# A change to a kernel

A Trainium2 kernel in raw Bass. Each change is traced through the code before it is run; then its result is given, and at the end why.

## The inputs

From the reference program:

~~~python
D_MODEL = 1024
BATCH = 1
SEQ = 1024
DEPTH = 2
N_MIXERS = 2
EXPAND = 2
D_INNER = EXPAND * D_MODEL
POOL_WINDOWS = (2, 4, 8, 16)
N_POOL_GROUPS = len(POOL_WINDOWS)
POOL_GROUP_DIM = D_INNER // N_POOL_GROUPS
SB_HEADS = 16
SB_QK_DIM = 64
SB_V_DIM = D_INNER // SB_HEADS
SB_QK_WIDTH = SB_HEADS * SB_QK_DIM
Q_BLOCK = 128
RMS_EPS = 1e-6
N_POOL_LAYERS = (DEPTH + 1) // 2
N_SB_LAYERS = DEPTH // 2
DEPTH_2 = 1
CHUNK = 64
N_MIXERS_2 = 3
N_LAYERS_A = len(range(0, DEPTH_2, N_MIXERS_2))
N_LAYERS_B = len(range(1, DEPTH_2, N_MIXERS_2))
N_LAYERS_C = len(range(2, DEPTH_2, N_MIXERS_2))
D_FF = 4 * D_MODEL
CONV_W = 4
GDN_DK = 128
GDN_DV = 128
GDN_HEADS = D_MODEL // GDN_DK
GDN_QK = GDN_HEADS * GDN_DK
GDN_V = GDN_HEADS * GDN_DV
GDN_CONV_CH = 2 * GDN_QK + GDN_V
GDN_IN = GDN_CONV_CH + GDN_V + 2 * GDN_HEADS
S5_GROUP = 16
S5_GROUPS = D_MODEL // S5_GROUP
S5_STATE = 64
M2_INNER = 2 * D_MODEL
M2_HEAD_DIM = 64
M2_HEADS = M2_INNER // M2_HEAD_DIM
M2_GROUPS = 8
def setup_inputs(seed=0):
    out = dict(first_inputs(seed))
    for name, value in second_inputs(seed + 1).items():
        if name != "x":
            out[name + "_2"] = value
    return out
def setup_inputs(seed=0):
    import zlib
    import numpy as np
    out = dict(_drawn_inputs(seed))
    spreads = {}
    factors = {'pool_scale': 4.441,
     'norm_mix_g_2': 3.075,
     'norm_mlp_g_2': 11.326,
     'gdn_o_norm_g_2': 17.82,
     'final_norm_g_2': 7.672}
    for name, (base, spread) in spreads.items():
        noise = np.random.default_rng([zlib.crc32(name.encode()), seed]).standard_normal(out[name].shape)
        drawn = base * np.exp(spread * noise) if base else spread * noise
        out[name] = __import__('jax').numpy.asarray(drawn.astype(out[name].dtype))
    for name, factor in factors.items():
        out[name] = (out[name] * factor).astype(out[name].dtype)
    return out
~~~

## The kernel

This version passes the check below. Parts that the changes do not touch are left out, as marked.

~~~python
import concourse.bass as bass
from concourse import mybir
from concourse.alu_op_type import AluOpType as ALU
from contextlib import ExitStack, contextmanager
import numpy as np
F32, F32R = mybir.dt.float32, mybir.dt.float32r
ACT = mybir.ActivationFunctionType
P = 128
S, D, DI = 1024, 1024, 2048
HALF = 512
KC, TT = D // P, S // P
GROUPS, WINDOWS = 4, (2, 4, 8, 16)
PAD = max(WINDOWS)
EPS = 1e-6
class Tally:
    def __init__(self, start=0):
        self.base, self.n, self.turn, self.per = start, 0, None, 0
# ... lines 18 to 25 left out
    def fixed(self):
# ... lines 27 to 37 left out
        tally.base, tally.n, tally.turn, tally.per = tally.base + per * count, 0, None, 0
SB_HEADS, SB_QK = 16, 64
HEADS, TAPS, LEVELS = 8, 4, 7
LEVEL0, BLK = 4, 16
LN_EXP = 'natural_log_exp_and_others'
def build(nc, t, out):
    ctx = ExitStack()
    with ctx:
# ... lines 46 to 165 left out
        y_g = place("delta_mixed", [P, HEADS, S])
        kT, qT, qn, k_next = (place(n, [P, S]) for n in ("k_conv", "q_or_v_conv", "q_normed", "k_normed_next"))
        square_q, square_k = qn, k_next
        qn, k_next = (x[:, :].rearrange("p (c n) -> p c n", n=P) for x in (qn, k_next))
        vT = qT
        xc = place("conv_in", [P, TAPS - 1 + S])
# ... lines 172 to 178 left out
        Gn, bn, glast, kdec_s, cd_s, eg_s = (place(n, [P, HEADS, TT]) for n in
# ... lines 180 to 190 left out
        conv_w = place("conv_taps", [P, TAPS, 3 * HEADS])
# ... lines 192 to 198 left out
        g_dram = nc.dram_tensor("log_decay_dram", (HEADS, S), F32).ap()
# ... lines 200 to 226 left out
        PRE = {n: i + 1 for i, n in enumerate(["ones", "zeros", "ab0", "ab1", "ax", "cl", "sp", "decay", "g", "G", "Gn", "bn", "gl", "dl", "neg"])}
        PRA = {n: i + 1 for i, n in enumerate(["alog", "exp", "ln", "beta", "kdec", "cd", "eg"])}
# ... lines 229 to 231 left out
        conv_done, mean_rounded = sem("conv_done"), sem("mean_rounded")
# ... lines 233 to 243 left out
        row_landed, silu_in, silu_done, conv_step = sem("row_landed"), sem("silu_in"), sem("silu_done"), sem("conv_step")
        pre_pe, pre_dve, pre_act, pre_pool, g_saved = sem("pre_products"), sem("pre_vector"), sem("pre_scalar"), sem("pre_pool"), sem("g_saved")
# ... lines 246 to 280 left out
            def did(self, name, ins):
                kind = 0 if (self.mine, 0) in EVENTS and name in EVENTS[self.mine, 0][1] else 1
                s, names = EVENTS[self.mine, kind]
                assert names[self.next[kind] % len(names)] == name, (name, names[self.next[kind] % len(names)])
                self.next[kind] += 1
                ins.then_inc(s, 1)
# ... lines 287 to 325 left out
        OUT_ADDED = {y[:2]: n + 1 for n, y in enumerate((g, j, c) for g, j, x in OUT for c in {"t2": (12, 21), "t3": (22,)}.get(x, ()))}
        OUT_OWN, OUT_NEXT = {0: "t3", 2: "t1", 4: "b21", 6: "t4", 8: "b22", 28: "t4", 30: "b22"}, {18: "b11", 20: "t2", 22: "t3", 24: "t1", 26: "b21"}
        OUT_BEGUN = 5
        OUT_CLOSE = (4, 0, 5, 1, 6, 2, 7, 3)
        N_OUT, N_OUT_TAKEN, N_OUT_COPIED, N_OUT_SUMS, N_OUT_ADDED, N_OUT_LANDED = len(OUT), len(OUT_TAKEN), len(OUT_COPIED), len(OUT_SUMS), 24, 4 * 64
        BASE_PRODUCT, BASE_TAKEN, BASE_COPIED, BASE_SUMS = (OUT_STAGES * x for x in (N_OUT, N_OUT_TAKEN, N_OUT_COPIED, N_OUT_SUMS))
        BASE_ADDED, BASE_LANDED, BASE_BLOCK, BASE_BLOCK_LANDED = (OUT_STAGES * x for x in (N_OUT_ADDED, N_OUT_LANDED, 14, 32))
        UP_PRODUCTS = BASE_PRODUCT + 7 * UP_PAIRS
        UP_ALL_TAKEN, UP_ALL_COPIED, UP_ALL_SUMS = BASE_TAKEN + UP_PAIRS * len(UP_TAKEN), BASE_COPIED + UP_PAIRS, BASE_SUMS + 4 * UP_PAIRS
        OUT_LAST, OUT_AT_ROW_SUM = MIX_AT[1, 3, "b11"], MIX_AT[1, 3, "t1"] + 1
        assert max(OUT_ADDED.values()) == N_OUT_ADDED
        def out_final(c):
            return OUT_TAKEN[1, c % 4, "t4" if c >= 4 else "b22"]
        def out_bank(j, x):
            return 4 * (j % 2) + DOWN_BANK[x]
        def out_landed(g, j):
            return 64 * (2 * g + j // 2 + 1)
        def out_ring(n, q):
            return (q + 3 * n) % 7
        def out_raw(n, g, j):
            return out_first_raw if (n, g, j) == (1, 0, 0) else down_raw[j % 2]
        def out_sum(n, g, j):
            return out_first_sum if n == 1 and g == 0 and j < 2 else out_row_sum
        def down_source(j, x, row_sum=row_sum, from_raw=None):
            first, second = from_raw or down_raw[j % 2]
            lower, upper = slice(0, HALF), slice(HALF, 2 * HALF)
            return {"b11": first[:, lower], "t2": first[:, lower], "t3": second[:, lower], "t1": row_sum[j % 2][:, :],
                    "b21": first[:, upper], "t4": second[:, upper], "b22": first[:, upper]}[x]
# ... lines 354 to 365 stand in the diff
            if hop < OUT_AT:
                return [(f, hop - OUT_FIRST) for f in range(2) if hop >= OUT_FIRST]
            return [(2 + x // OUT_K, x % OUT_K) for x in range(6 * OUT_K) if OUT_AT + x * OUT_HOPS // (6 * OUT_K) == hop]
        def out_taken_at(f):
            return OUT_AT - 1 + f if f < 2 else OUT_AT + (OUT_K * (f - 2) + OUT_K - 1) * OUT_HOPS // (6 * OUT_K) + 1
        CHUNK_ORDER = (4, 0, 1, 2, 3, 5, 6, 7)
        NS = 12
        LATE = {2: ((1, 0, 2), (1, 2, 4)), 3: ((1, 4, 6), (1, 6, 8)), 4: ((2, 0, 2), (2, 2, 4)), 5: ((2, 4, 6), (2, 6, 8)),
                6: (None, (3, 0, 1)), 7: ((3, 1, 2), (3, 2, 3)), 8: ((3, 3, 4), (3, 4, 5)), 9: (None, (3, 5, 6)), 10: ((3, 6, 7), (3, 7, 8)),
                11: ((4, 0, 1), (4, 1, 2))}
        LAST = {0: ((4, 2, 3), (4, 3, 4)), 1: (None, (4, 4, 5)), 2: ((4, 5, 6), (4, 6, 8)), 3: ((5, 0, 1), (5, 1, 2)),
                4: ((5, 2, 3), (5, 3, 4)), 5: (None, (5, 4, 5)), 6: ((5, 5, 6), (5, 6, 7)), 7: ((5, 7, 8), None)}
        GATE_SPLIT = 9
        V1_STAGED, GATE_TAKEN, GATE_SIGMOID, GATE_PRODUCT, O_TAKEN = 11, (3, 8), (4, 9), (5, 9), 8
        def step_of(n):
            k, c = n % NS // 4, n % 4
            return k, c, HALF if k == 2 else c * P + P, (0, 1, 1)[k], (0, 1, 0)[k]
        H2 = SB_HEADS // 2 - 1
        N_CONST_DMA = 5
        x_nat = t["x"].rearrange("b (t p) d -> p (b t) d", p=P)
        def rows(w):
            return w.rearrange("a (k p) n -> p (a k) n", p=P)
        w_in0, w_out0 = rows(t["pool_w_in"]), rows(t["pool_w_out"])
        w_grp = t["pool_w"].rearrange("a g (k p) n -> p (a g k) n", p=P)
        w_in1, w_out1 = rows(t["sb_w_in"]), rows(t["sb_w_out"])
        out_rows = out.rearrange("b (c p) d -> p (b c) d", p=P)
        w_in2, w_out2 = rows(t["gdn_w_in_2"]), rows(t["gdn_w_out_2"])
        w_up, w_down = rows(t["mlp_w1_2"]), rows(t["mlp_w2_2"])
        block = ctx.enter_context(nc.Block())
        @block.sync
        def _(sp):
# ... lines 397 to 402 left out
            def load(src, k, asked=None):
                slot = tile.fixed % 2
# ... lines 405 to 414 left out
            def delta_const(i):
                if i < TAPS:
                    vec2(conv_w[:, i, :], t["gdn_conv_w_2"][0, i].rearrange("(k p) -> p k", p=P))
                elif i == TAPS:
                    vec2(o_gain[:, :], t["gdn_o_norm_g_2"].rearrange("a p -> p a"))
                elif i == TAPS + 1:
                    vec2(head_par[:, 0:1], t["gdn_a_log_2"].rearrange("a p -> p a"))
                elif i == TAPS + 2:
# ... lines 423 to 491 left out
            for i in range(TAPS + 3):
# ... lines 493 to 515 left out
            def load_qk(h):
                slot = tile.fixed % 2
# ... lines 518 to 534 left out
            slot = tile.fixed % 2
# ... lines 536 to 603 left out
            slot = tile.fixed % 2
# ... lines 605 to 651 left out
            with turns(sp, HEADS - 2, [(tile, 4), (nbs, 16 * NB), (xbs, 16)]) as e:
# ... lines 653 to 660 left out
            ev.head = HEADS - 2
            next_row(HEADS - 2)
# ... lines 663 to 772 left out
        def _(pool):
# ... lines 774 to 877 left out
            pool.memset(xc[:, 0:TAPS - 1], 0.0).then_inc(conv_in_zeroed, 1)
# ... lines 879 to 935 left out
            with turns(pool, HEADS - 2, [(rw, 16), (nbb, 16), (bst, 29)]) as e:
                ev.head = e
                head()
            ev.head = HEADS - 2
# ... lines 940 to 978 left out
        def _(pe):
# ... lines 980 to 982 left out
            def gemm(kc, cols, rhs, ready=None):
                slot = tile.fixed % 2
                pe.wait_ge(weights_lo, tile.value(3))
                tile.add()
                for m in range(cols):
                    for h in range(2):
                        bank = half.fixed % 4
                        if half.turn is None and half.fixed < 8:
                            bank = (bank + 6 - 4 * (bank > 1))
                            if half.fixed == 6:
# ... lines 993 to 1006 left out
            A = lambda k, c: (A_hi[:, k, c], A_lo[:, k, c])
# ... lines 1008 to 1016 left out
            def first_part(slot, h, k):
                bank, at = 2 * slot + h, k * P
                hi, lo = A(k, slice(h * HALF, h * HALF + HALF))
# ... lines 1020 to 1053 left out
            def group(first=False):
                for c in range(2 * first, 8):
                    gemm(KC, 1, A)
# ... lines 1057 to 1090 left out
            assert half.fixed % 4 == 0
# ... lines 1092 to 1094 left out
            def gemm_part(part_tile, h, k0, k1, rhs, end=KC):
                slot, bank = part_tile % 2, half.fixed % 2
                if k0 == 0:
                    if h == 0:
                        pe.wait_ge(weights_lo, tile.value(3))
                        tile.add()
                    pe.wait_ge(bank_free, half.value(3))
                for k in range(k0, k1):
                    hi, lo = rhs(k, slice(h * HALF, h * HALF + HALF))
                    whi, wlo = w_hi[slot][:, k * P:k * P + P], w_lo[slot][:, k * P:k * P + P]
                    pe.matmul(psum[:, bank, :], whi, hi, start=(k == 0), stop=False)
                    pe.matmul(psum[:, bank, :], whi, lo, start=False, stop=False)
                    last = pe.matmul(psum[:, bank, :], wlo, hi, start=False, stop=(k == end - 1))
                if k1 == end:
                    half.add()
                    last.then_inc(bank_full, 1)
# ... lines 1111 to 1147 left out
            def slots(b, first, end, project=True, last=False, fill=None):
                def part(n, i):
                    if n in fill and fill[n][i]:
                        piece, k0, k1 = fill[n][i]
                        gemm_part(base[0] + piece // 2, piece % 2, k0, k1, A)
                for n in range(first, end):
# ... lines 1154 to 1159 left out
                    if n == 0 and project:
                        base[0] = tile.fixed
# ... lines 1162 to 1164 left out
                    elif project:
                        gemm_part(base[0] + piece // 2, piece % 2, k0, k0 + 2, A)
# ... lines 1167 to 1173 left out
                    elif project:
                        gemm_part(base[0] + piece // 2, piece % 2, k0 + 2, k0 + 4, A)
# ... lines 1176 to 1181 left out
            base = [tile.fixed]
# ... lines 1183 to 1195 left out
            def closing_half(part_tile, n=0):
                slot, bank = part_tile % 2, half.fixed % 2
# ... lines 1198 to 1201 left out
                for i, k in enumerate(OUT_CLOSE):
# ... lines 1203 to 1208 left out
                    hi, lo = A(k, slice(0, HALF))
# ... lines 1210 to 1218 left out
            gemm_part(base[0], 1, 0, KC, A)
            for h in range(2):
                gemm_part(base[0] + 1, h, 0, KC, A)
            for n in range(3):
                logits(n, 0)
            gemm_part(base[0] + 2, 0, 0, KC, A)
            turn_v(0)
            gemm_part(base[0] + 2, 1, 0, KC, A)
            for n in range(2):
                logits(n + 3, 0)
                if n == 0:
                    base[0] = tile.fixed
                gemm_part(base[0], 0, 4 * n, 4 * n + 2, A)
                turn_weights(n)
                gemm_part(base[0], 0, 4 * n + 2, 4 * n + 4, A)
# ... lines 1234 to 1239 left out
            assert half.fixed % 4 == 0
            values(2, 1)
            for q in range(N_OUT):
                out_product(1, q)
                if q == OUT_LAST + 2:
                    pe.wait_ge(product_taken, N_OUT_TAKEN + OUT_TAKEN[1, 2, "b22"])
                    pe.wait_ge(mid_weighted, 2 * KC)
                    mid_means(0).then_inc(mid_summed, 1)
                if q == OUT_LAST + 4:
                    mid_means(1).then_inc(mid_summed, 1)
            Bs = lambda k, c: (B_hi[:, k, c], B_lo[:, k, c])
            def ring_tile():
                base = tile.fixed
                for h in range(2):
                    gemm_part(base, h, 0, KC, A)
            base = [tile.fixed]
            closing_half(base[0], 1)
            mid_means(3).then_inc(mid_mean, 1)
            pe.wait_ge(product_taken, 2 * N_OUT_TAKEN)
            gemm_part(base[0], 1, 0, KC, A)
            ring_tile()
            pe.wait_ge(pre_dve, PRE["G"])
            pe.wait_ge(pre_act, PRA["beta"])
            for c in range(TT):
                pe.transpose(psum[:, 4, c * 8:c * 8 + 8], GT8[:, c, :], ident[0:8, 0:8])
                last = pe.transpose(psum[:, 6, c * 8:c * 8 + 8], abT[32:40, c * P:c * P + P], ident[32:40, 32:40])
            last.then_inc(pre_pe, 1)
            base[0] = tile.fixed
            gemm_part(base[0], 0, 0, KC, A)
# ... lines 1269 to 1275 stand in the diff
                if k == 0:
                    if h == 0:
                        pe.wait_ge(weights_lo, tile.value(3))
                        tile.add()
                    pe.wait_ge(bank_free, half.value(3))
                    half.add()
                hi, lo = A(k, slice(h * HALF, h * HALF + HALF))
                whi, wlo = w_hi[slot][:, k * P:k * P + P], w_lo[slot][:, k * P:k * P + P]
                pe.matmul(psum[:, bank, :], whi, hi, start=(k == 0), stop=False)
                pe.matmul(psum[:, bank, :], whi, lo, start=False, stop=False)
                last = pe.matmul(psum[:, bank, :], wlo, hi, start=False, stop=(k == OUT_K - 1))
                if k == OUT_K - 1:
                    last.then_inc(bank_full, 1)
            def hop(n, kind):
                base = tile_at[0]
                if kind == "last":
                    for f, k in out_triples(n):
                        if f == 0:
                            pe.wait_ge(yg_lo, k + 1)
                        out_part(base + f // 2, f, k)
                    return
                for f, k in triples_first(n) if kind == "first" else triples(n):
                    gemm_part(base + f // 2, f % 2, k, k + 1, A)
            tile_at = [0]
            def turn_all(src, bank):
                for c in range(TT):
                    last = pe.transpose(psum[:, bank + c // 4, (c % 4) * P:(c % 4) * P + P], src(c), ident[:, :])
# ... lines 1303 to 1328 left out
            def out2_tile(between):
                slot = tile.fixed % 2
                pe.wait_ge(weights_lo, tile.value(3))
                tile.add()
                for first, end in ((0, OUT_K), (OUT_K, KC)):
                    for h in range(2):
                        bank = (half.fixed + h) % 4
                        if first == 0:
                            pe.wait_ge(bank_free, half.value(1 + h))
                        for k in range(first, end):
                            if h == 0 and k == OUT_K:
                                pe.wait_ge(yg_lo, KC)
                            hi, lo = A(k, slice(h * HALF, h * HALF + HALF))
                            whi, wlo = w_hi[slot][:, k * P:k * P + P], w_lo[slot][:, k * P:k * P + P]
                            pe.matmul(psum[:, bank, :], whi, hi, start=(k == 0), stop=False)
                            pe.matmul(psum[:, bank, :], whi, lo, start=False, stop=False)
                            last = pe.matmul(psum[:, bank, :], wlo, hi, start=False, stop=(k == KC - 1))
                            if h == 0 and k == 5:
                                between()
                        if first:
                            last.then_inc(bank_full, 1)
                half.add(2)
            def head(kind):
                ev.next[0] = 0
                tile_at[0] = tile.fixed
                ev.prep = 1
                at_hop = [0]
                def fill():
                    n = at_hop[0]
                    hop(n, kind)
                    if kind != "last":
                        if n in (7, 9):
                            norm_sum("k", (n - 7) // 2)
                        if n in (12, 14):
                            scores_k((n - 12) // 2)
                        if n in (19, 21):
# ... lines 1365 to 1372 stand in the diff
                for l in range(LEVEL0, LEVELS):
                    if l > LEVEL0:
                        ev.wait("dve", f"X_{l - 1}")
                    w = 1 << l
                    for c in range(TT):
                        last = pe.matmul(psum[:, 4, c * 64:c * 64 + 64].rearrange("p (b w) -> p b w", w=w), NT[:, c, :], even(c, l), start=True, stop=True)
                    ev.did(f"P{l}", last)
                    ev.did(f"T{l - 1}", turn_all(lambda c: X[:, c, :], 6))
                    fill()
                    ev.wait("dve", f"P1_{l}")
                    ev.wait("act", f"XT{l - 1}")
                    for c in range(TT):
                        if l == LEVELS - 1:
                            last = pe.matmul(psum[0:64, 6 + c // 4, (c % 4) * P:(c % 4) * P + P], P1[:, c, :], XT[:, c, :], start=True, stop=True)
                        else:
                            last = pe.matmul(psum[:, 5, c * 64:c * 64 + 64], XT[:, c, :], P1[:, c, :], start=True, stop=True)
                    ev.did(f"Q{l}", last)
                    if l == LEVEL0:
                        pe.wait_ge(silu_done, v_silu[0])
                        ev.now("dve", "kdec")
                        ev.did("turn_v", turn_all(lambda c: vT[:, c * P:c * P + P], 2))
                    fill()
                fill()
                ev.wait("dve", f"X_{LEVELS - 1}")
                ev.wait("act", "vn")
                for c in range(TT):
                    ob = psum[:, 2 + c // 4, (c % 4) * P:(c % 4) * P + P]
                    if c:
# ... lines 1401 to 1411 left out
                        pe.matmul(psum[:, 6, 0:P], kd[:, c, :], vw[:, :], start=True, stop=True)
                    ev.did(f"S{c}", pe.matmul(ob, vw[:, :], QD[:, c, :], start=(c == 0), stop=True, skip_group_check=True))
                    fill()
                def osums():
                    ev.wait("dve", "olo")
                    for h in range(2):
                        hs = slice(h * HALF, h * HALF + HALF)
                        pe.matmul(psum[:, 6 + h, :], mean_r[:, :], square_hi["o"][:, hs], start=True, stop=False)
                        last = pe.matmul(psum[:, 6 + h, :], mean_r[:, :], square_lo["o"][:, hs], start=False, stop=True)
                    ev.did("osums", last)
                if kind == "last":
                    fill()
                    ev.wait("dve", "oT")
                    out2_tile(osums)
                else:
                    ev.wait("dve", "oT")
                    turn_k()
                    fill()
                    scores()
                    fill()
                    osums()
                    fill()
                    fill()
                    ev.wait("act", "oln")
                    assert at_hop[0] == HOPS
            v_silu = [0]
            pe.wait_ge(mean_rounded, 1)
# ... lines 1439 to 1457 stand in the diff
                v_silu[0] = 4 * e + 3
                head("full")
            ev.head = HEADS - 1
            v_silu[0] = 4 * HEADS - 1
            assert half.fixed % 4 == 2
            head("last")
            gemm(1, 4, lambda k, c: A(OUT_K, c))
            for m in range(5, KC):
                gemm(KC, 1, A)
            kp = [0]
            def paced():
                pe.wait_ge(state_lo, st_lo.value(max(CHUNK_ORDER.index(k) for k in range(kp[0] + 1)) + 1))
                kp[0] += 1
            def plain_tile(t):
                slot = tile.fixed % 2
                pe.wait_ge(weights_lo, tile.value(3))
                tile.add()
                for h in (1, 0) if t == 3 else (0, 1):
                    if t < 2:
                        bank = half.fixed % 4
                        pe.wait_ge(bank_free, half.value(1))
                        half.add()
                    else:
                        bank = 4 + 2 * (t - 2) + h
                        pe.wait_ge(norm_act, UP_ROOT)
                    for k in range(KC):
                        if t == h == 0:
# ... lines 1485 to 1607 left out
        def _(act):
# ... lines 1609 to 1611 left out
            def split_weights(done):
                slot = tile.fixed % 2
# ... lines 1614 to 1796 left out
            def split_double(done):
                landed[tile.fixed % 2].add(16)
# ... lines 1799 to 1879 left out
            act.activation(head_par[:, 2:3], head_par[:, 0:1], ACT.Exp).then_inc(pre_act, 1)
# ... lines 1881 to 1894 left out
            act.activation(sp8[:, :], sp8[:, :], ACT.Exp).then_inc(pre_act, 1)
            act.wait_ge(pre_act, PRA["exp"])
            act.activation(sp8[:, :], sp8[:, :], ACT.Ln, bias=1.0).then_inc(pre_act, 1)
            act.activation(abT[32:40, :], abT[32:40, :], ACT.Sigmoid).then_inc(pre_act, 1)
# ... lines 1899 to 1912 left out
            def decays():
                ev.wait("pool", "maskD")
                ev.did("expD", act.activation(Dm[:, :, :], Dm[:, :, :], ACT.Exp))
            def decay_rows():
                ev.did("expG", act.activation(Gb[:, :, :], Gb[:, :, :], ACT.Exp))
            def squares_q():
                act.wait_ge(silu_done, sdn.value())
                ev.did("sqq", act.activation(flat(qn), qT[:, :], ACT.Square))
                ev.did("qhi", act.activation(square_hi["q"][:, :], qT[:, :], ACT.Square))
# ... lines 1922 to 1925 left out
            def norm_roots(which, banks=(7, 7)):
                squares = (qn, k_next)["qk".index(which)]
                for h in range(2):
                    ev.wait("pe", f"{which}_sum{h}")
                    ev.did(f"{which}_ln{h}", act.activation(squares[:, 4 * h:4 * h + 4, :].rearrange("p c n -> p (c n)"), psum[:, banks[h], :], ACT.Ln,
                                                            bias=eps_col[:, 0:1], scale=float(D)))
                ev.wait("act", f"{which}_ln1")
                ev.did(f"{which}_root", act.activation(flat(squares), flat(squares), ACT.Exp, scale=-0.5))
            def round_mixed(k):
                act.activation(A_hi[:, k, :], y_g[:, k, :], ACT.Copy).then_inc(yg_hi, 1)
            def head(kind):
                ev.next[0] = 0
                def fill(n):
# ... lines 1939 to 1962 left out
                    if n == 7:
                        decays()
                    if n == 8:
                        norm_roots("k")
                        decay_rows()
                    if n == 16:
                        silu(qT, True)
                        squares_q()
                        act.preload_act_table_set(LN_EXP)
                    if n == 19:
                        norm_roots("q")
                    if n == 29:
                        silu(vT, True)
                        act.preload_act_table_set(LN_EXP)
                ev.prep = 1
                n = 0
                for l in range(LEVEL0, LEVELS):
                    ev.wait("pe", f"T{l - 1}")
                    ev.did(f"XT{l - 1}", copy3(flat(XT), bl(6)))
                    if l == LEVEL0:
                        ev.wait("pe", "turn_v")
                        ev.did("vn", copy3(flat(vn), bl(2)))
                    fill(n); n += 1
                    fill(n); n += 1
                while n < 30:
                    fill(n); n += 1
                ev.wait("dve", "oT")
                ev.did("osq", act.activation(vn[:, :, :], oT[:, :, :], ACT.Square))
                ev.did("ohi", act.activation(square_hi["o"][:, :], flat(oT), ACT.Square))
                ev.wait("pe", "osums")
                ev.did("oln", act.activation(flat(vn), bl(6), ACT.Ln, bias=eps_col[:, 0:1], scale=float(D // P)))
                ev.wait("act", "oln")
                ev.did("ors", act.activation(flat(vn), flat(vn), ACT.Exp, scale=-0.5))
                if kind == "last":
                    split_weights(halves.value())
                    halves.add(2)
            split_weights(halves.value())
            halves.add(2)
            act.activation(mean_r[:, :], mean_of[:, :], ACT.Copy).then_inc(mean_rounded, 1)
            silu(kT, True)
            act.wait_ge(pre_pe, 1)
# ... lines 2004 to 2016 stand in the diff
            for b in range(1, P // BLK, 2):
                r = slice(b * BLK, b * BLK + BLK)
                act.dma_start(nb_dram[b].rearrange("c r n -> r c n"), NT[r, :, r], allow_slow_non_contiguous=True).then_inc(blocks_saved, 16)
            silu(qT, True)
            squares_q()
            act.preload_act_table_set(LN_EXP)
            norm_roots("q", (7, 6))
            split_weights(halves.value())
            halves.add(2)
            silu(vT, True)
            act.preload_act_table_set(LN_EXP)
            act.wait_ge(inverse_saved, 16)
            for b in range(1, P // BLK, 2):
                r = slice(b * BLK, b * BLK + BLK)
                act.dma_start(X[r, :, r], xb_dram[b].rearrange("c r n -> r c n"), allow_slow_non_contiguous=True).then_inc(x_blocks, 16)
            with turns(act, HEADS - 1, [(tile, 4), (landed[0], 32), (landed[1], 32), (halves, 8), (sl_in, 1), (cd_in, 3), (sdn, 4)]) as e:
                ev.head = e
                head("full")
            ev.head = HEADS - 2
            y2_of_head_6 = ev.at("dve", "y2")
            ev.head = HEADS - 1
            head("last")
            ev.wait("dve", "y2")
            round_mixed(HEADS - 1)
            def next_state(i):
                c = CHUNK_ORDER[i]
                act.wait_ge(mix_chunk, i + 1)
# ... lines 2044 to 2209 left out
        def _(dve):
# ... lines 2211 to 2217 left out
            def split_weights():
                slot = tile.fixed % 2
                dve.wait_ge(weights_hi, tile.add())
                dve.tensor_tensor(w_lo[slot][:, :], raw[slot][:, :], w_hi[slot][:, :].bitcast(F32), ALU.subtract).then_inc(weights_lo, 1)
            def take():
                bank = half.fixed % 4
                if half.turn is None and 4 <= half.fixed < 8:
# ... lines 2225 to 2465 left out
            def take2():
                bank = half.fixed % 2
# ... lines 2468 to 2643 left out
            def did(name, ins):
                pre[0] += 1
                assert PRE[name] == pre[0], name
                ins.then_inc(pre_dve, 1)
            def after(name):
                dve.wait_ge(pre_dve, PRE[name])
            did("ones", dve.memset(reset[:, :, :], 1.0))
            after("ones")
# ... lines 2652 to 2662 left out
            after("ax")
            did("cl", dve.tensor_scalar(sp8[:, :], gT8[:, :], 40.0, None, ALU.min))
            dve.wait_ge(norm_act, nact.add(2))
            def rescale(first, end):
                for k in range(first, end):
                    dve.scalar_tensor_tensor(out=hacc_o[:, k, :], in0=hacc_o[:, k, :], scalar=gains[:, 2, k:k + 1], in1=vn[:, :, :].rearrange("p c n -> p (c n)"),
                                             op0=ALU.mult, op1=ALU.mult).then_inc(rescaled, 1)
            rescale(0, 2)
            dve.wait_ge(pre_act, PRA["ln"])
            did("sp", dve.tensor_tensor(sp8[:, :], sp8[:, :], gT8[:, :], ALU.max))
            did("decay", dve.tensor_scalar(head_par[:, 3:4], head_par[:, 2:3], -1.0, None, ALU.mult))
            after("decay")
            did("g", dve.tensor_scalar(gT8[:, :], sp8[:, :], head_par[:, 3:4], None, ALU.mult))
            after("g")
            did("G", dve.tensor_tensor_scan(GT8[:, :, :].rearrange("h c n -> h (c n)"), reset[:, :, :].rearrange("h c n -> h (c n)"), gT8[:, :], 0.0, ALU.mult, ALU.add))
            cst = Tally()
            def evac(h):
                src = take2()
                dve.tensor_tensor(xc[:, TAPS - 1 + h * HALF:TAPS - 1 + (h + 1) * HALF], src, inv[:, h * HALF:(h + 1) * HALF], ALU.mult).then_inc(bank_free, 1)
            def tap(dst, i, which, done=conv_done):
                w = conv_w[:, i, which]
                if i == 0:
                    dve.wait_ge(bank_free, half.value(4))
                    dve.tensor_scalar(dst[:, :], xc[:, 0:S], w, None, ALU.mult).then_inc(conv_step, 1)
                else:
                    dve.wait_ge(conv_step, cst.value())
                    ins = dve.scalar_tensor_tensor(out=dst[:, :], in0=xc[:, i:i + S], scalar=w, in1=dst[:, :], op0=ALU.mult, op1=ALU.add)
                    ins.then_inc(conv_step if i < TAPS - 1 else done, 1)
                if i < TAPS - 1:
                    cst.add()
            split_weights()
            dve.wait_ge(conv_in_zeroed, 1)
            for h in range(2):
                evac(h)
            dve.wait_ge(pre_pe, 1)
            pg = lambda b: psum[:, b, 0:64].rearrange("p (c h) -> p h c", h=8)
            did("Gn", dve.tensor_copy(Gn[:, :, :], pg(4)))
            did("bn", dve.tensor_copy(bn[:, :, :], pg(6)))
            for i in range(TAPS):
                tap(kT, i, slice(HEADS, HEADS + 1))
            split_weights()
            dve.wait_ge(conv_done, 1)
            evac(0)
            dve.wait_ge(pre_pe, 2)
            did("gl", dve.tensor_copy(glast[:, :, :].rearrange("p h c -> p (h c)"), psum[:, 5, 0:64]))
            after("gl")
            did("dl", dve.tensor_tensor(kdec_s[:, :, :], glast[:, :, :], Gn[:, :, :], ALU.subtract))
            ev = Events(dve, "dve")
            flat = lambda x: x[:, :, :].rearrange("p c n -> p (c n)")
            def square_rest(which):
                squares = {"k": k_next, "q": qn, "o": vn}[which]
# ... lines 2714 to 2724 stand in the diff
            one = lambda i: slice(i, i + 1) if isinstance(i, int) else bass.ds(i, 1)
            per_chunk = lambda x, f: x[:, one(f), :].rearrange("p a c -> p c a").to_broadcast([P, TT, P])
            def normed_k():
                ev.wait("act", "k_root")
                ev.did("kn", dve.tensor_tensor(flat(k_next), flat(k_next), kT[:, :], ALU.mult))
            def normed_q():
                ev.wait("act", "q_root")
                ev.did("qn", dve.scalar_tensor_tensor(out=flat(qn), in0=flat(qn), scalar=float(P) ** -0.5, in1=qT[:, :], op0=ALU.mult, op1=ALU.mult))
            def system(h, bank=7):
                ev.wait("pe", f"scores_k{h}")
                if h == 0:
                    ev.wait("pool", "Db")
                cs = slice(4 * h, 4 * h + 4)
                ev.did(f"NT{h}", dve.tensor_tensor(NT[:, cs, :], psum[:, bank, :].rearrange("p (c n) -> p c n", n=P), Db[:, cs, :], ALU.mult))
            def k_to_end(f):
                ev.wait("pe", "turn_k")
                ev.did("kdec", dve.tensor_tensor(kd[:, :, :], b3(2), per_chunk(kdec_s, f), ALU.mult))
            def scores_decayed():
                ev.wait("pe", "scores")
                ev.did("QD", dve.tensor_tensor(flat(QD), bl(4), flat(Dm), ALU.mult))
            def q_decayed():
                ev.wait("act", "expG")
                ev.did("qd", dve.tensor_tensor(flat(qd), flat(qn), flat(Gb), ALU.mult))
            def stage_gate(dst, h):
                src = take2()
                dve.tensor_tensor(dst[:, h * HALF:(h + 1) * HALF], src, inv[:, h * HALF:(h + 1) * HALF], ALU.mult).then_inc(bank_free, 1)
                if h == 1:
# ... lines 2752 to 2754 left out
                dst = hacc[:, m, h * HALF:h * HALF + HALF]
                dve.tensor_tensor(dst, dst, src, ALU.add).then_inc(bank_free, 1)
            def add_out2(m, h):
                if h == 0:
                    dve.wait_ge(stream_back[m % 2], back[m % 2].add(16))
                add_to(hacc_o, m, h, take2())
            def rest_mixed(k):
                dve.wait_ge(yg_hi, k + 1)
                dve.tensor_tensor(A_lo[:, k, :], y_g[:, k, :], A_hi[:, k, :].bitcast(F32), ALU.subtract).then_inc(yg_lo, 1)
            def head(kind, e):
                ev.next[0] = 0
                col = lambda x, c: x[:, one(e), c:c + 1].rearrange("p a b -> p (a b)")
                def fill(n):
                    if n == 18 and kind != "last":
                        square_rest("q")
                    if n in ((4, 14, 20, 27) if kind == "last" else (4, 12, 18, 30)):
                        split_weights()
                    if kind == "last":
                        if n == 0:
                            stage_gate(kT, 1)
                        if 0 < n <= OUT_K:
                            rest_mixed(n - 1)
                        for f in range(8):
                            if out_taken_at(f) == n:
                                add_out2(f // 2, f % 2)
                        return
                    if n in (16, 19):
# ... lines 2782 to 2789 stand in the diff
                        evac((n - 23) // 2)
                    if n == 31 and kind == "full":
                        evac(0)
                    for start, dst, which in ((0, kT, 1), (12, qT, 0), (25, vT, 2)):
                        if start <= n < start + TAPS:
                            tap(dst, n - start, one(e + which * HEADS + 1))
                    if n in (4, 16, 29):
                        dve.wait_ge(conv_done, cdn.add())
                    if n == 6:
                        square_rest("k")
                    if n == 11:
                        normed_k()
                    if n in (13, 15):
                        system((n - 13) // 2)
                    if n == 24:
                        normed_q()
                n = 0
                ev.prep = 1
                for l in range(LEVEL0, LEVELS):
                    w = 1 << l
                    ev.wait("pe", f"P{l}")
                    ev.did(f"P1_{l}", dve.tensor_tensor(P1[:, :, :], psum[:, 4, :].rearrange("p (c n) -> p c n", n=64),
                                                       lmask[:, l - LEVEL0:l - LEVEL0 + 1, :].to_broadcast([P, TT, 64]), ALU.mult))
                    fill(n); n += 1
                    ev.wait("pe", f"Q{l}")
                    if l == LEVELS - 1:
                        ev.did(f"X_{l}", dve.tensor_tensor(XT[0:64, :, :].rearrange("p c n -> p (c n)"), XT[0:64, :, :].rearrange("p c n -> p (c n)"),
# ... lines 2817 to 2820 left out
                    ev.did(f"X_{l}", dve.tensor_tensor(x, x, psum[:, 5, :].rearrange("p (b w) -> p b w", w=w), ALU.subtract))
                    fill(n); n += 1
                fill(n); n += 1
                for c in range(TT):
                    if c:
                        ev.wait("pe", f"K{c}")
                        if c == 1:
                            ev.wait("act", "vn")
                        ev.did(f"R{c}", dve.scalar_tensor_tensor(out=R[:, :], in0=psum[:, 4, 0:P], scalar=col(eg_s, c), in1=vn[:, c, :], op0=ALU.mult, op1=ALU.add))
                        fill(n); n += 1
                    ev.wait("pe", f"U{c}")
                    ev.did(f"vw{c}", dve.tensor_scalar(vw[:, :], psum[:, 5, 0:P], col(bn, c), None, ALU.mult))
                    fill(n); n += 1
                    if c < TT - 1:
                        ev.wait("pe", f"S{c}")
                        if c:
                            ev.did(f"St{c}", dve.scalar_tensor_tensor(out=St[:, :], in0=St[:, :], scalar=col(cd_s, c), in1=psum[:, 6, 0:P], op0=ALU.mult, op1=ALU.add))
                        else:
                            ev.did(f"St{c}", dve.tensor_copy(St[:, :], psum[:, 6, 0:P]))
                        fill(n); n += 1
                ev.wait("pe", f"S{TT - 1}")
                ev.did("oT", dve.tensor_copy(flat(oT), bl(2)))
                fill(n); n += 1
                if kind != "last":
                    k_to_end(e + 1)
                    fill(n); n += 1
                    square_rest("o")
                    scores_decayed()
# ... lines 2849 to 2854 stand in the diff
                ev.wait("act", "ors")
                ev.did("y1", dve.tensor_tensor(flat(oT), flat(oT), flat(vn), ALU.mult))
                dve.wait_ge(silu_done, sdn.value(1 if kind == "last" else 3))
                sdn.add(4)
                ev.wait("dve", "y1")
                dve.wait_ge(stream_saved, 32)
# ... lines 2861 to 2889 stand in the diff
            for e, kind in ((HEADS - 2, "last_gate"), (HEADS - 1, "last")):
                ev.head = e
                head(kind, e)
            rest_mixed(HEADS - 1)
            def take_chunk(i):
                c = CHUNK_ORDER[i]
                for h in range(2):
                    add_to(hacc_o, c, h, take())
                dve.wait_ge(bank_free, half.value(4))
                dve.sem_inc(mix_chunk, 1)
            def next_rest(i):
                c = CHUNK_ORDER[i]
                dve.wait_ge(state_hi, sth.add())
                dve.scalar_tensor_tensor(out=B_lo[:, c, :], in0=hacc_o[:, c, :], scalar=gains[:, 4, c:c + 1],
                                         in1=B_hi[:, c, :].bitcast(F32), op0=ALU.mult, op1=ALU.subtract).then_inc(state_lo, 1)
            split_weights()
            dve.wait_ge(stream_back[0], back[0].add(16))
            take_chunk(0)
            split_weights()
            next_rest(0)
            for i in range(1, 5):
                take_chunk(i)
            for i in range(1, 5):
                next_rest(i)
                if i == 2:
                    split_weights()
            for i in range(5, KC):
                if i < KC - 1:
# ... lines 2918 to 2967 left out
            def plain_relu(t, h):
                p, w = t // 2, t % 2
                bank = half.fixed % 4 if t < 2 else 4 + 2 * w + h
# ... lines 2971 to 2990 left out
            assert nact.fixed == UP_ROOT
# ... lines 2992 to 3165 left out
~~~

## The check

Each version is built for the chip and then run in the instruction-level simulator with its race detector on. The run must end, and the outputs must be finite and agree with the reference within bounds. A version can fail by a data race, a semaphore race, a deadlock, NaN or inf, wrong values, a read of memory that it has not written, or a refusal by the build. The simulator fills memory that was never written with NaN and refuses most reads of bytes that still belong to an earlier tile.

## Change 1, to the kernel above

~~~diff
--- before.py
+++ after.py
@@ -354,12 +354,12 @@
         PRE_POOL = 3 + 2 * (LEVELS - LEVEL0)
         def triples(hop):
             return [(x // KC, x % KC) for x in range(64) if x * HOPS // 64 == hop]
-        AHEAD, IN_INVERSE = KC - 2, (2, 1, 2, 1, 2, 1, 1)
+        AHEAD, IN_INVERSE = KC + 2, (2, 1, 1, 1, 1, 1, 1)
         def triples_first(hop):
             if hop < len(IN_INVERSE):
                 first = AHEAD + sum(IN_INVERSE[:hop])
                 return [(x // KC, x % KC) for x in range(first, first + IN_INVERSE[hop])]
-            return [(x // KC, x % KC) for x in range(2 * KC, 8 * KC)
+            return [(x // KC, x % KC) for x in range(AHEAD + sum(IN_INVERSE), 8 * KC)
                     if hop == (7 + (x - 2 * KC) * 10 // (2 * KC) if x < 4 * KC else x * HOPS // 64)]
         OUT_K, OUT_FIRST, OUT_AT, OUT_HOPS = KC - 1, 2, 9, 22
         def out_triples(hop):
@@ -1269,7 +1269,7 @@
             pe.wait_ge(pre_pool, PRE_POOL)
             pe.wait_ge(pre_dve, PRE["Gn"])
             pe.matmul(psum[:, 5, 0:64], last_row[:, :], Gn[:, :, :].rearrange("p h c -> p (h c)"), start=True, stop=True).then_inc(pre_pe, 1)
-            gemm_part(base[0], 1, 0, KC, A)
+            gemm_part(base[0], 1, 0, 6, A)
             ev = Events(pe, "pe")
             def out_part(part_tile, f, k):
                 slot, bank, h = part_tile % 2, f % 2, f % 2
@@ -1365,8 +1365,8 @@
                             norm_sum("q", (n - 19) // 2)
                     at_hop[0] += 1
                 if kind == "first":
-                    for k in range(AHEAD):
-                        gemm_part(tile_at[0], 0, k, k + 1, A)
+                    for x in range(AHEAD):
+                        gemm_part(tile_at[0], x // KC, x % KC, x % KC + 1, A)
                 pe.wait_ge(x_blocks, blk.add(16 * P // BLK))
                 ev.now("dve", "NT1")
                 ev.now("dve", "QD")
@@ -1439,19 +1439,20 @@
             pe.wait_ge(pre_dve, PRE["bn"])
             for h in range(2):
                 norm_sum("k", h, 7 - h)
+            gemm_part(base[0], 1, 6, KC, A)
             base[0] = tile.fixed
-            gemm_part(base[0], 0, 0, 6, A)
+            gemm_part(base[0], 0, 0, 4, A)
             for h in range(2):
                 scores_k(h, 7 - h)
-            gemm_part(base[0], 0, 6, KC, A)
+            gemm_part(base[0], 0, 4, KC, A)
             gemm_part(base[0], 1, 0, KC, A)
+            base[0] = tile.fixed
+            gemm_part(base[0], 0, 0, KC, A)
             for h in range(2):
                 norm_sum("q", h, 7 - h)
-            base[0] = tile.fixed
-            gemm_part(base[0], 0, 0, KC, A)
+            gemm_part(base[0], 1, 0, KC, A)
             turn_k()
             scores()
-            gemm_part(base[0], 1, 0, KC, A)
             head("first")
             with turns(pe, HEADS - 2, [(tile, 4), (half, 8), (blk, 16 * P // BLK)]) as e:
                 ev.head = e + 1
@@ -2004,13 +2005,13 @@
             act.wait_ge(g_saved, 16)
             squares_k(1)
             act.preload_act_table_set(LN_EXP)
+            decays()
+            norm_roots("k", (7, 6))
+            decay_rows()
             act.wait_ge(pre_dve, PRE["dl"])
             act.activation(kdec_s[:, :, :], kdec_s[:, :, :], ACT.Exp).then_inc(pre_act, 1)
             act.activation(cd_s[:, :, :], glast[:, :, :], ACT.Exp).then_inc(pre_act, 1)
             act.activation(eg_s[:, :, :], Gn[:, :, :], ACT.Exp).then_inc(pre_act, 1)
-            decays()
-            norm_roots("k", (7, 6))
-            decay_rows()
             split_weights(halves.value())
             halves.add(2)
             ev.wait("dve", "NT1")
@@ -2714,11 +2715,7 @@
                 ev.wait("act", f"{which}hi")
                 ev.did(f"{which}lo", dve.tensor_tensor(square_lo[which][:, :], flat(squares), square_hi[which][:, :].bitcast(F32), ALU.subtract))
             square_rest("k")
-            dve.wait_ge(pre_act, PRA["eg"])
-            did("neg", dve.tensor_scalar(eg_s[:, :, :], eg_s[:, :, :], -1.0, None, ALU.mult))
-            after("neg")
-            evac(1)
-            tap(qT, 0, slice(0, 1))
+            rescale(2, 3)
             sdn, cdn = Tally(3), Tally(3)
             bl = lambda b: psum[:, b:b + 2, :].rearrange("p b n -> p (b n)")
             b3 = lambda b: psum[:, b:b + 2, :].rearrange("p b (c n) -> p (b c) n", n=P)
@@ -2782,8 +2779,6 @@
                         stage_gate(gT, (n - 16) // 3)
                     if n == 31 and kind == "last_gate":
                         stage_gate(kT, 0)
-                    if n == 0:
-                        evac(1)
                     if n in (5, 9):
                         evac((n - 5) // 4)
                     if n in (23, 25):
@@ -2849,6 +2844,8 @@
                     fill(n); n += 1
                     q_decayed()
                     fill(n); n += 1
+                if kind == "full":
+                    evac(1)
                 if kind == "last":
                     square_rest("o")
                     add_out2(3, 1)
@@ -2861,29 +2858,35 @@
                 yb = y_g[:, one(e), :].rearrange("p a n -> p (a n)")
                 ev.did("y2", dve.scalar_tensor_tensor(out=yb, in0=flat(oT), scalar=o_gain[:, :], in1=(kT if kind == "last" else gT)[:, :], op0=ALU.mult, op1=ALU.mult))
                 ev.wait("dve", "y2")
+            evac(1)
             normed_k()
-            tap(qT, 1, slice(0, 1))
+            tap(qT, 0, slice(0, 1))
             for h in range(2):
                 system(h, 7 - h)
-            for i in range(2, TAPS):
+            for i in range(1, TAPS):
                 tap(qT, i, slice(0, 1))
+            dve.wait_ge(pre_act, PRA["eg"])
+            did("neg", dve.tensor_scalar(eg_s[:, :, :], eg_s[:, :, :], -1.0, None, ALU.mult))
+            after("neg")
             split_weights()
             dve.wait_ge(conv_done, 2)
             evac(0)
+            rescale(3, 4)
             square_rest("q")
             evac(1)
+            for i in range(TAPS):
+                tap(vT, i, slice(2 * HEADS, 2 * HEADS + 1))
             normed_q()
             ev.wait("dve", "qn")
-            for i in range(TAPS):
-                tap(vT, i, slice(2 * HEADS, 2 * HEADS + 1))
             dve.wait_ge(conv_done, 3)
+            evac(0)
             split_weights()
+            evac(1)
             k_to_end(0)
             scores_decayed()
             q_decayed()
-            evac(0)
             ev.wait("pool", "xb")
-            rescale(2, KC)
+            rescale(4, KC)
             with turns(dve, HEADS - 2, [(tile, 4), (half, 8), (cst, 9), (sdn, 4), (cdn, 3)]) as e:
                 ev.head = e
                 head("full", e)
~~~

### Trace

1. The hunks in diff order.
 - `AHEAD` goes from 6 to 10 and `IN_INVERSE` from sum 10 to sum 8; the `triples_first` range starts at 18. This touches PSUM banks 0/1, `weights_lo`, `bank_free`.
 - PE prelude: one half is cut at k=6 and finished after `norm_sum("k")`; the next is cut at 4; the k tile of head 1 moves around `norm_sum("q")` and `turn_k`.
 - PE head "first": the lead spans two halves.
 - ACT prelude: the three exps on `kdec_s`, `cd_s`, `eg_s` move behind `decays`, `norm_roots("k")`, `decay_rows`.
 - DVE prelude: `neg`, `evac(1)` and `tap(qT, 0)` move later; `rescale` is cut into 2-3, 3-4, 4-KC.
 - DVE head: `evac(1)` leaves fill 0 and goes to the end of a "full" head, and before the loop for the first.
 - DVE prelude tail: the `vT` taps move ahead of `normed_q()`; `evac(0)` and `evac(1)` go before `k_to_end(0)`.

2. Coverage of `triples_first`. AHEAD issues x=0..9. Hop 0 takes 10 and 11, hops 1 to 6 take 12, 13, 14, 15, 16, 17. From 18: 7 + 20//16 = 8, so hop 7 takes nothing. x=31 gives 7 + 150//16 = 16, and from 32 on the old formula stands. Each of the 64 values is met once, in order. In the lead, x=8 gives `gemm_part(tile_at[0], 1, 0, 1, A)`, with h=1, k=0: no tile add, correct.

3. Half numbers, with half 0 the first ring half for `kT`: k0 = 0,1; q0 = 2,3; v0 = 4,5; k1 = 6,7; then q1 = 8,9; gate = 10,11; v1 = 12,13; k2 = 14,15. DVE waits `bank_free, half.value(4)` for everything it took, so PE's `half.value(3)` asks that half h-2 is freed.

4. Does the longer lead deadlock? Half 9 needs half 7 freed, and DVE's new `evac(1)` before the loop frees it without needing the head. Half 10 (x=16, hop 5) needs half 8 freed, by `evac` at DVE fill 5. DVE reaches fill 5 after `Q6`, and PE marks `Q6` before hop 5. No cycle appears in the printed lines.

5. Prelude order, PE against DVE. Half 3 is finished before `scores_k`; DVE takes it with `evac(1)` before `normed_k`, and `kn` feeds `scores_k`. Half 5 needs half 3 freed: done. Half 6 needs half 4 freed, by `evac(0)` after `conv_done` 2, and the k1 split just before it. ACT's k1 split comes before its wait for `NT1`. Half 7 needs half 5 freed, by `evac(1)` after `square_rest("q")`, which needs only ACT. `norm_sum("q")` follows half 6 and needs `qlo`. `scores()` comes after half 7, so DVE's `evac(1)` of half 7 is served. No cycle.

6. The exps. ACT order kdec, cd, eg is kept, so the `PRA` numbers hold. DVE waits `PRA["eg"]` before `neg`, and `after("neg")` stays, both ahead of `k_to_end(0)` and the loop, the printed DVE readers of `kdec_s` and `eg_s`. Pool's lines are left out.

7. The steady heads. A "full" head takes halves at fills 5, 9, 16, 19, 23, 25, 31 and at its end: 8, which matches `(half, 8)`. The end `evac(1)` needs PE's last hop; that hop follows `osums`, which needs `olo`, given earlier by `square_rest("o")`. The writes to `xc` follow the `conv_done` wait at fill 29. In head HEADS-2 the taps of `kT` read halves taken at the end of the last "full" head, and `tap(..., 0)` waits on `bank_free`. This closes.

8. The moved `vT` taps. The new DVE lines are `square_rest("q")`, `evac(1)`, `for i in range(TAPS): tap(vT, i, ...)`, `normed_q()`, `ev.wait("dve", "qn")`, `dve.wait_ge(conv_done, 3)`. Which bytes does `vT` own? The declaration says `vT = qT`: one buffer.
 `normed_q` does `ev.wait("act", "q_root")` and then multiplies `flat(qn)` by `in1=qT[:, :]`. In the old order this read, with the wait on `qn`, stood before the first tap of `vT`. Now tap 0 writes `dst[:, :] = xc * w` over the silu of q, and taps 1 to 3 add to it.

9. Is the early write ordered against ACT's reads of `qT`? `square_rest("q")` waits `qhi`, the last ACT read of `qT` in `squares_q`. That side holds.

10. Is the read in `normed_q` ordered after tap 3's write? Tap 3 increments `conv_done`; taps 1 to 3 wait only on `conv_step` for the tap before. The wait `conv_done >= 3` stands after `normed_q`. The only wait between is `q_root` from ACT, whose chain is `q_sum`, `q_ln`, `q_root`, fed by `qlo`; nothing of it depends on tap 3. So a DVE write of `qT` and a DVE read of `qT` are adjacent with no semaphore. The Trainium skill's page "VectorE: DVE Perf Modes" says that the pipeline drain does not make a same-engine read-after-write safe. The kernel itself waits on own results elsewhere, as in `ev.wait("dve", "y1")`.

11. A second conflict on the same bytes: ACT runs `silu(vT, True)` after the q1 split. Its output lands in `vT`, hence `qT`, once tap 3 is in. The body of `silu` is left out, but the usual condition is the convolution's completion, and `normed_q` no longer precedes that completion. The ACT rewrite and the DVE read may thus overlap too.

12. Even with a lucky order, `qn` would be the q root times the raw v convolution, so head 0's scores and output would be wrong. That would be the value fault behind the race.

13. Remaining places: `rescale` pieces cover 0-2, 2-3, 3-4, 4-KC, each k once. DVE event order klo, kn, NT0, NT1, qlo, qn, kdec, QD, qd is unchanged, so `Events.did` does not assert.

14. Ranking. The unordered DVE write and read of `qT` under the name `vT` exist on every schedule, and the race detector meets them in the prelude, before any output is compared. Wrong values stand behind. The forecast is a data race.

Verdict before the run: it fails with a data race (chance of passing: 3 in 100).

### Result

The version failed with a data race.

~~~text
RaceCondition: Single-core race (core 0)
READ(q_or_v_conv_180) without proper synchronization with prior op WRITE(q_or_v_conv_180) which is Activation instruction #1065, but this READ is only synchronized with Activation instructions through #1063.
Prior Instruction I-12130 : ACT Activation wait:S[conv_done]>=3 out=[dt.float32@q_or_v_conv_180_set:[[1024, 128], [1, 1024]]] in=[dt.float32@q_or_v_conv_180_set:[[1024, 128], [1, 1024]], 0, 1, 0] func=ActivationFunctionType.Silu  update:S[silu_done]++1
Current Instruction I-15326 : DVE TensorScalarPtr wait:S[prep_scalar]>=12 out=[dt.float32@q_normed_181_set:[[1024, 128], [1, 1024]]] in=[dt.float32@q_normed_181_set:[[1024, 128], [1, 1024]], 0.08838834764831845, dt.float32@q_or_v_conv_180_set:[[1024, 128], [1, 1024]]] op0=AluOpType.mult reverse0=False op1=AluOpType.mult reverse1=False apply_transpose=False is_tensor_scalar_addr=False is_scalar_tensor_tensor=True is_tensor_tensor_scan=False negate_second_output=False  update:S[prep_vector]++1
~~~

## Trying a fix

Steps 8 and 11 found it: I-12130, Activation #1065, is the Silu over `vT` after `conv_done` 3, and I-15326 is `normed_q` reading `qT`, synchronized by `prep_scalar` 12 only through #1063. The repair must finish that read before the `vT` taps.

~~~diff
--- before.py
+++ after.py
@@ -2875,8 +2875,8 @@
             square_rest("q")
             evac(1)
+            normed_q()
+            ev.wait("dve", "qn")
             for i in range(TAPS):
                 tap(vT, i, slice(2 * HEADS, 2 * HEADS + 1))
-            normed_q()
-            ev.wait("dve", "qn")
             dve.wait_ge(conv_done, 3)
             evac(0)
~~~

With `qn` awaited before the first `vT` tap, neither the taps nor the Silu behind `conv_done` 3 can touch `qT` during its last read. `q_root` needs `norm_sum("q")` after half 6, whose bank and weights are served earlier, so no cycle appears. Event and half counts stay. The remaining risk is a second fault in the longer lead, the moved `evac(1)` or left-out Pool lines; it looks small. Chance of passing: 87 in 100.

The patched version passed the check.

The run confirms that waiting for `qn` before the first `vT` tap ends the reported race, and that no second fault stood behind it in the simulator; the patched version was not run on a chip. The patch cures the fault. It gives up one part of the change, the `vT` taps ahead of `normed_q()`, and with it their overlap with the wait for `q_root`; the rest of the change stays.

## Why change 1 failed

The deciding rule is the code's own: the shared name `vT = qT`, and a wait that does not cover the last writer. In ACT's order `norm_roots("q", (7, 6))` stands before `split_weights` and `silu(vT, True)`, so waiting for `q_root` covers nothing of the silu.

Before the change, `normed_q()` and the wait for `qn` stood ahead of the first tap, so the taps, and the silu that they release, came after the read was complete.

A chip would be harmed. DVE's program order alone puts v's convolution over q before the read, and the silu can overwrite it too.

The trace in hindsight. Step 8 decided it by noticing `vT = qT`, and step 11 named the reported pair, ACT's silu write against the read in `normed_q()`. Step 14 is false in taking "The unordered DVE write and read of `qT`" as what "the race detector meets": the message names the ACT write. Step 12's "raw v convolution" supposes a read that comes before the silu; in this run the message gives the silu write as prior to the read. The DVE pair of step 10 is a real missing wait by the skill page, but the message does not report it. The counts of steps 2, 3, 4 and 7 hold. Step 11 rested on the left-out body of `silu`; the message settles its `conv_done` wait. The DVE pair and the value fault are absent from the patched version, where `qn` is waited for before tap 0.

To carry over. When a block of writes is moved across a read, resolve aliases such as `vT = qT` first, then settle which value the read must see. Writes of a later value must be ordered after the read, and the read after the writes of the value that it needs: for DVE and ACT instructions, as here, by a wait or, within one engine, an explicit drain. Count among the writers another engine that the moved block's semaphore releases.
